# A change to a kernel

A Trainium2 kernel in raw Bass. Each change is traced through the code before it is run; then its result is given, and at the end why.

## The inputs

From the reference program:

~~~python
D_MODEL = 1024
BATCH = 1
SEQ = 256
DEPTH = 1
MIX_WIDTH = D_MODEL
ATTN_HEAD_DIM = 64
ATTN_WIDTH = MIX_WIDTH // 2
ATTN_HEADS = ATTN_WIDTH // ATTN_HEAD_DIM
RWKV_HEAD_DIM = 64
RWKV_WIDTH = MIX_WIDTH - ATTN_WIDTH
RWKV_HEADS = RWKV_WIDTH // RWKV_HEAD_DIM
DILATED_PATTERNS = ((128, 1), (512, 4), (2048, 16))
ATTN_BLOCK = 128
DECAY_LORA = 64
ICLR_LORA = 64
GATE_LORA = 128
N_EXPERTS = 32
TOP_K = 4
D_FF = D_MODEL
SWIGLU_LIMIT = 7.0
SWIGLU_ALPHA = 1.702
MOE_BLOCK = 256
RMS_EPS = 1e-5
GN_EPS = 64e-5
SHIFT_WIDTH = 3 * RWKV_WIDTH + DECAY_LORA + ICLR_LORA + GATE_LORA
IN_WIDTH = 3 * ATTN_WIDTH + SHIFT_WIDTH
kernel_name = "hybrid_dilated_attn_rwkv7_moe"
F32 = jnp.float32
_drawn_inputs = setup_inputs
def setup_inputs(seed: int = 0) -> dict:
    key = jax.random.key(seed)
    ks = jax.random.split(key, 24)
    L = DEPTH
    nrm = lambda k, shape, scale: jax.random.normal(k, shape, F32) * scale
    return {
        "x": nrm(ks[0], (BATCH, SEQ, D_MODEL), 1.0),
        "norm_mix_g": 1.0 + nrm(ks[1], (L, D_MODEL), 0.02),
        "w_in": nrm(ks[2], (L, D_MODEL, IN_WIDTH), D_MODEL ** -0.5),
        "shift_mu": jax.random.uniform(ks[3], (L, SHIFT_WIDTH), F32, 0.2, 0.8),
        "decay_w0": -0.6 + nrm(ks[4], (L, RWKV_WIDTH), 0.3),
        "w_decay_up": nrm(ks[5], (L, DECAY_LORA, RWKV_WIDTH), 0.1),
        "iclr_a0": nrm(ks[6], (L, RWKV_WIDTH), 0.1),
        "w_iclr_up": nrm(ks[7], (L, ICLR_LORA, RWKV_WIDTH), 0.1),
        "w_gate_lr_up": nrm(ks[8], (L, GATE_LORA, RWKV_WIDTH), GATE_LORA ** -0.5),
        "k_k": 0.85 + nrm(ks[9], (L, RWKV_WIDTH), 0.02),
        "k_a": 1.0 + nrm(ks[10], (L, RWKV_WIDTH), 0.02),
        "r_k": nrm(ks[11], (L, RWKV_HEADS, RWKV_HEAD_DIM), 0.1),
        "gn_w": 1.0 + nrm(ks[12], (L, RWKV_WIDTH), 0.02),
        "gn_b": nrm(ks[13], (L, RWKV_WIDTH), 0.01),
        "w_out": nrm(ks[14], (L, MIX_WIDTH, D_MODEL), MIX_WIDTH ** -0.5),
        "norm_ffn_g": 1.0 + nrm(ks[15], (L, D_MODEL), 0.02),
        "w_router": nrm(ks[16], (L, D_MODEL, N_EXPERTS), D_MODEL ** -0.5),
        "b_router": nrm(ks[17], (L, N_EXPERTS), 0.01),
        "w_gate_up": nrm(ks[18], (L, N_EXPERTS, D_MODEL, 2 * D_FF), D_MODEL ** -0.5),
        "b_gate_up": nrm(ks[19], (L, N_EXPERTS, 2 * D_FF), 0.01),
        "w_down": nrm(ks[20], (L, N_EXPERTS, D_FF, D_MODEL), D_FF ** -0.5),
        "b_down": nrm(ks[21], (L, N_EXPERTS, D_MODEL), 0.01),
        "norm_final_g": 1.0 + nrm(ks[22], (D_MODEL,), 0.02),
    }
def setup_inputs(seed=0):
    import zlib
    import numpy as np
    out = dict(_drawn_inputs(seed))
    spreads = {}
    factors = {'k_k': 6.081, 'b_gate_up': 8.0, 'b_down': 8.0, 'norm_final_g': 2.819}
    for name, (base, spread) in spreads.items():
        noise = np.random.default_rng([zlib.crc32(name.encode()), seed]).standard_normal(out[name].shape)
        drawn = base * np.exp(spread * noise) if base else spread * noise
        out[name] = __import__('jax').numpy.asarray(drawn.astype(out[name].dtype))
    for name, factor in factors.items():
        out[name] = (out[name] * factor).astype(out[name].dtype)
    return out
~~~

## The kernel

This version passes the check below. Parts that the changes do not touch are left out, as marked.

~~~python
from contextlib import ExitStack
import numpy as np
import concourse.bass as bass
from concourse import mybir
F32 = mybir.dt.float32
BF16 = mybir.dt.bfloat16
I32 = mybir.dt.int32
U32 = mybir.dt.uint32
ALU = mybir.AluOpType
ACT = mybir.ActivationFunctionType
AX = mybir.AxisListType
P = 128
D = 1024
SEQ = 256
NT = SEQ // P
KT = D // P
AW = 512
RW = 512
HD = 64
H = 8
FT = RW // P
LORA = 256
IN_W = 3 * AW + 3 * RW + LORA
CH = 64
NCH = SEQ // CH
LEVELS = 6
E = 32
TOPK = 4
FF = 1024
# ... lines 30 to 32 left out
CHUNK = 4096
RING = 6
# ... lines 35 to 44 left out
C_LEVEL = C_MASK4 + 4 * CH
C_A = C_LEVEL + LEVELS * CH
C_IOTA2, C_TRI, C_ONE, C_IOTA32, C_ECOL, C_J = 0, 128, 256, 384, 416, 417
C_B = 440
def shape_constants():
# ... lines 50 to 55 left out
    a[:, C_EYE2:C_EYE2 + HD] = np.tile(np.eye(HD), (2, 1))
# ... lines 57 to 61 left out
    for n, m in enumerate(masks):
        a[:, C_MASK4 + n * CH:C_MASK4 + (n + 1) * CH] = np.tile(m, (2, 1))
# ... lines 64 to 79 left out
def program(nc, x, g_mix, w_in, mu, w0, w_dec, a0, w_icl, w_gat, k_k, k_a, r_k, gn_w, gn_b, w_out, g_ffn, w_router,
            b_router, w_gu, b_gu, w_dn, b_dn, g_fin, const_a, const_bias, const_b, out):
    with ExitStack() as ctx:
# ... lines 83 to 86 left out
        ring = sb("ring", [P, RING, CHUNK])
        resid = sb("resid", [P, NT, D])
        arena = sb("arena", [P, 12, 1024])
        attn = sb("attn", [P, 3, 1024])
        stage = sb("stage", [P, 4, 1024])
# ... lines 92 to 94 left out
        ca = sb("ca", [P, C_A])
# ... lines 96 to 103 left out
        bank = [ctx.enter_context(nc.psum_tensor(f"bank{i}", [P, 512], F32)) for i in range(8)]
# ... lines 105 to 108 left out
        eye2 = ca[:, C_EYE2:C_EYE2 + HD]
        mask4 = ca[:, C_MASK4:C_MASK4 + 4 * CH]
        def level_mask(n):
            return ca[:, C_LEVEL + (n - 1) * CH:C_LEVEL + n * CH].unsqueeze(1).to_broadcast([P, H, CH])
        def blk(i, n=1):
            return arena[:, i:i + n, :].rearrange("p b c -> p (b c)")
        def tiles(ap):
            return ap.rearrange("p (f t) -> p f t", t=SEQ)
        B_R, B_S, B_I, B_X, B_KK, B_G, B_C, B_AR, B_A, B_K, B_V = 0, 1, 2, 3, 4, 5, 6, 7, 9, 10, 11
        rT, kT, vT = blk(B_R), blk(B_K), blk(B_V)
# ... lines 119 to 124 left out
        aT = blk(B_A)
        ar = blk(B_AR, 2).rearrange("p (f w t) -> p f w t", w=2, t=SEQ)
        xn = arena[:, B_R:B_R + 2, :]
        xT = stage[:, 0:2, :].rearrange("p b c -> p (b c)").rearrange("p (k t) -> p k t", t=SEQ)
        wlo = stage[:, 2:4, :].rearrange("p b c -> p (b c)").rearrange("p (k n) -> p k n", n=LORA)
        qA, kA = tiles(attn[:, 0, :]), tiles(attn[:, 1, :])
        vA = attn[:, 2, :].rearrange("p (t n) -> p t n", n=AW)
        slot = [ring[:, i, :].rearrange("p (k n) -> p k n", k=KT) for i in range(RING)]
        work = ring[:, 2:4, :].rearrange("p b c -> p (b c)")
# ... lines 134 to 143 stand in the diff
        wo = ring[:, 4:6, :].rearrange("p b c -> p (b c)").rearrange("p (m n) -> p m n", m=KT)
        sflat = stage[:, :, :].rearrange("p b c -> p (b c)")
        sc_s = [sflat[:, 384 * i:384 * i + 384] for i in range(2)]
# ... lines 147 to 155 stand in the diff
        state = attn[:, 2, :].rearrange("p (c f i) -> p c f i", c=NCH, f=FT)
        stmp = blk(B_R)[:, 0:FT * HD].rearrange("p (f i) -> p f i", f=FT)
        yc = blk(B_S)
        ysq = blk(B_R)
        xs = arena[:, B_R:B_R + 2, :]
        xsplit = attn[:, :, :].rearrange("p b c -> p (b c)").bitcast(BF16).rearrange("p (t s n) -> p t s n", t=NT, s=3)
        hT = stage[:, 0:2, :].rearrange("p b c -> p (b c)").rearrange("p (k t) -> p k t", t=SEQ)
# ... lines 163 to 171 stand in the diff
        m_p = mz[:, 4608:4672].bitcast(BF16).rearrange("p (t c) -> p t c", t=NT)
        m_sel = mz[:, 4672:4704].bitcast(BF16)
        rs = stage[:, 3, :]
# ... lines 175 to 195 left out
        names = ("id_in gm_in ca_in vec_in wlo_in up_in bias_in cb_in wo_in braw_in route_in gfin_in out_done "
                 "v_chain a_chain p_chain xn_done xt_pe xt_done vt_pe vt_done proj_pe zcopy zshift zpad0 tanh_done sgd_done "
                 "dec_pe icl_pe gat_pe sdec_done sicl_done gat_done exps_done sq_done ss_pe nrm_done bprod_done bsum_pe "
                 "bonus_done tilde_done tok_pe tok_done s_pe s_max e_done en_done et_pe et_done pv_pe attn_done "
# ... lines 200 to 206 stand in the diff
        s_x = [sem(f"x_in{t}") for t in range(NT)]
        s_win = [sem(f"win_in{i}") for i in range(RING)]
        s_ring = [sem(f"ring_in{i}") for i in range(RING)]
# ... lines 210 to 216 left out
        def expert_chunk(e, c):
            if c < 4:
                return w_gu[0, e].rearrange("(p c t) n -> c p (t n)", c=4, t=2)[c]
            return w_dn[0, e].rearrange("(h p t) n -> h p (t n)", h=2, t=4)[c - 4]
        @block.sync
        def _(sp):
            for t in range(NT):
                sp.dma_start(resid[:, t, :], x[0, P * t:P * t + P, :]).then_inc(s_x[t], 16)
            sp.dma_start(ca[:, 0:P], const_a[:, 0:P]).then_inc(s["id_in"], 16)
            sp.dma_start(gmix[:, :], g_mix[0].rearrange("(p k) -> p k", k=KT)).then_inc(s["gm_in"], 16)
            sp.dma_start(wlo, w_in[0].rearrange("(p k) n -> p k n", k=KT)[:, :, 3 * AW + 3 * RW:IN_W]).then_inc(s["wlo_in"], 16)
# ... lines 228 to 230 left out
            for src, n in rows:
                sp.dma_start(vrow[at:at + n, :], src.rearrange("(r c) -> r c", c=P)).then_inc(s["vec_in"], 16)
                at += n
            sp.dma_start(ca[:, P:C_A], const_a[:, P:C_A]).then_inc(s["ca_in"], 16)
            order = [3, 4, 5, 0, 1, 2]
            for c in range(RING):
                cols = slice(AW * order[c], AW * order[c] + AW)
                sp.dma_start(slot[c], w_in[0].rearrange("(p k) n -> p k n", k=KT)[:, :, cols]).then_inc(s_win[c], 16)
                if c == 0:
                    sp.dma_start(wlor_d[0:64, :], w_dec[0]).then_inc(s["up_in"], 16)
                    sp.dma_start(wlor_d[64:128, :], w_icl[0]).then_inc(s["up_in"], 16)
                    sp.dma_start(wgt[:, :], w_gat[0]).then_inc(s["up_in"], 16)
            sp.dma_start(cb[:, :], const_b).then_inc(s["cb_in"], 16)
# ... lines 244 to 260 stand in the diff
            for c in (4, 5):
                sp.dma_start(ring[:, c, :], expert_chunk(0, c)).then_inc(s_ring[c], 16)
            sp.wait_ge(s["items_done"], 1)
            n_items = sp.value_load(rint[0:1, ITEMS:ITEMS + 1], min_val=E, max_val=ITEMS)
            with sp.Fori(1, n_items) as i:
                e = sp.value_load(rint[0:1, bass.ds(i, 1)], min_val=0, max_val=E - 1)
                gu = w_gu[0, bass.ds(e, 1)].rearrange("e (p c t) n -> c p (e t n)", c=4, t=2)
                dn = w_dn[0, bass.ds(e, 1)].rearrange("e (h p t) n -> h p (e t n)", h=2, t=4)
                for c in range(RING):
                    sp.wait_ge(s_free[c], i)
                    sp.dma_start(ring[:, c, :], gu[c] if c < 4 else dn[c - 4]).then_inc(s_ring[c], 16)
            for t in range(NT):
                sp.wait_ge(s["fin_done"], t + 1)
                sp.dma_start(out[0, P * t:P * t + P, :], yout[:, t, :]).then_inc(s["out_done"], 16)
            sp.wait_ge(s["out_done"], 16 * NT)
        @block.tensor
        def _(pe):
            def mm(o, l, r, start=True, stop=True):
                return pe.matmul(o, l, r, start=start, stop=stop, skip_group_check=True)
            def model_transposes(src, ready, done):
                for u in range(4):
                    t, k0 = u // 2, 4 * (u % 2)
                    pe.wait_ge(ready, t + 1)
# ... lines 284 to 293 left out
            def project(u):
# ... lines 295 to 305 left out
                else:
                    w, c0 = (wlo, 0) if u == 0 else (slot[(u - 1) // 2], 2 * P * ((u - 1) % 2))
# ... lines 308 to 347 left out
            for n in range(8):
                arr, t = n // 2, n % 2
                if n >= 4:
                    pe.wait_ge(s["tok_done"], n - 3)
                for f in range(FT):
                    src = (tiles(vT)[:, f, :], ar[:, f, 0, :], tiles(aT)[:, f, :], tiles(kT)[:, f, :])[arr]
                    m = pe.transpose(bank[n % 4][:, P * f:P * f + P], src[:, P * t:P * t + P], ident)
                m.then_inc(s["tok_pe"], 1)
# ... lines 356 to 373 left out
            def values(f):
# ... lines 375 to 377 left out
                for t in range(NT):
                    for hh in range(2):
                        h = 2 * f + hh
                        c0 = P * t
# ... lines 382 to 384 left out
            pe.wait_ge(s["bonus_done"], 1)
            pe.wait_ge(s["nrm_done"], 2)
            pe.wait_ge(s["tok_done"], 8)
            scores(0)
            scores(1)
            for f in range(FT):
                turn(f)
                if f + 2 < FT:
                    scores(f + 2)
                values(f)
            pe.wait_ge(s["attn_done"], FT)
# ... lines 396 to 415 stand in the diff
                    pe.wait_ge(s["lml_done"], 2 * (lv - 2) + t + 1)
# ... lines 417 to 470 stand in the diff
                pe.wait_ge(s["gc_done"], cc // 2 + 1)
                if cc >= 2:
                    pe.wait_ge(s["st_done"], cc - 1)
                if cc < NCH - 1:
                    for h in range(H):
                        f, hr = h // 2, head_rows[h % 2]
# ... lines 477 to 480 left out
                for h in range(H):
                    f, hr = h // 2, head_rows[h % 2]
                    m = mm(bank[1][hr, HD * f:HD * f + HD], state[hr, cc - 1, f, :], gg[hr, f, CH * cc:CH * cc + CH])
                m.then_inc(s["yp_pe"], 1)
            def project_out(n, k0):
                t, half = n // 2, n % 2
# ... lines 487 to 494 left out
            pe.wait_ge(s["gc_done"], 2)
# ... lines 496 to 501 left out
            pe.wait_ge(s["mix_done"], 1)
            for n in range(4):
                project_out(n, FT).then_inc(s["wo_pe"], 1)
# ... lines 505 to 529 left out
            pe.wait_ge(s["svt_done"], 1)
# ... lines 531 to 534 left out
            mm(bank[4][0:1, SEQ:SEQ + ITEMS], cb[0:E, C_ECOL:C_ECOL + 1], oh).then_inc(s["col_pe"], 1)
# ... lines 536 to 540 left out
            def gather():
                for k in range(KT):
                    for n in range(6):
                        t, part = n // 3, n % 3
# ... lines 545 to 547 left out
            def scatter(done):
                for t in range(NT):
                    for half in range(2):
                        r0 = slice(SLOTS * half, SLOTS * half + SLOTS)
                        m = mm(y[2 * t + half][:, :], m_gt[r0, P * t:P * t + P], m_os[r0, :], False, False)
                m.then_inc(done, 1)
# ... lines 554 to 560 stand in the diff
                pe.wait_ge(s["xg_ready"], i + 1)
                pe.wait_ge(s["gt_done"], i + 1)
                for c in range(4):
                    pe.wait_ge(s_ring[c], 16 * i + 16)
                    for k in range(2):
                        for col, b in ((0, b_g), (FF, b_u)):
                            for half in range(2):
                                c0 = 2 * FF * k + col + 512 * half
                                m = mm(b[SLOTS * half:SLOTS * half + SLOTS, :], xg[:, 2 * c + k, :], ring[:, c, c0:c0 + 512],
                                       c == 0 and k == 0, False)
                    m.then_inc(s_free[c], 1)
                pe.wait_ge(s["sel_ready"], i + 1)
# ... lines 573 to 579 stand in the diff
                pe.wait_ge(s["p_ready"], i + 2)
                gather()
                pe.wait_ge(s["act_done"], i + 1)
                for t in range(4):
# ... lines 584 to 590 left out
                for h in range(2):
                    pe.wait_ge(s_ring[4 + h], 16 * i + 16)
                    for t in range(4):
                        for half in range(2):
                            m = mm(b_d[SLOTS * half:SLOTS * half + SLOTS, :], actT[:, t, SLOTS * h:SLOTS * h + SLOTS],
                                   ring[:, 4 + h, FF * t + 512 * half:FF * t + 512 * half + 512], h == 0 and t == 0, False)
# ... lines 597 to 603 stand in the diff
            scatter(s["scf_pe"])
        @block.scalar
        def _(act):
# ... lines 607 to 612 left out
            for t in range(NT):
# ... lines 614 to 616 left out
                act.activation(st[:, 2 + t:3 + t], st[:, t:t + 1], ACT.Sqrt, scale=1.0 / D, bias=st[:, 6:7]).then_inc(s["hsq_done"], 1)
            def copy_unit(u):
                act.wait_ge(s["proj_pe"], u + 1)
                if 2 <= u < 7:
                    act.wait_ge(s["zshift"], 2 * (u - 1))
                src = bank[u % 4][:, :].rearrange("p (j t) -> p j t", j=2)
                if u < 7:
                    act.copy(zpad[:, u % 2, :, 1:], src).then_inc(s["zcopy"], 1)
                elif u < 9:
                    act.mul(qA[:, 2 * (u - 7):2 * (u - 7) + 2, :], src, HD ** -0.5).then_inc(s["zcopy"], 1)
                elif u < 11:
                    act.copy(kA[:, 2 * (u - 9):2 * (u - 9) + 2, :], src).then_inc(s["zcopy"], 1)
                else:
                    act.copy(vA[:, u - 11, :], bank[u % 4][:, :]).then_inc(s["zcopy"], 1)
# ... lines 631 to 646 left out
            for j in range(2):
                act.wait_ge(s["gat_pe"], j + 1)
                act.copy(gT[:, 512 * j:512 * j + 512], bank[4 + j][:, :]).then_inc(s["gat_done"], 1)
# ... lines 650 to 660 left out
            for u in range(7, 13):
                copy_unit(u)
            for n in range(8):
# ... lines 664 to 673 stand in the diff
                if f >= 1:
                    act.wait_ge(s["et_pe"], h - 1)
                for j, (c0, n) in enumerate(((0, P), (P, SEQ))):
                    c = 16 + 2 * h + j
                    act.activation(sc_e[h % 2][:, c0:c0 + n], sc_s[h % 2][:, c0:c0 + n], ACT.Exp,
                                   bias=st[:, c:c + 1], accum_out=st[:, c + 16:c + 17]).then_inc(s["e_done"], 1)
            def et_copy(h):
# ... lines 681 to 683 left out
                act.copy(sc_t[h % 2], bank[h % 2][:, 0:3 * P]).then_inc(s["et_done"], 1)
            exps(0)
            exps(1)
            for f in range(FT):
                et_copy(2 * f)
                et_copy(2 * f + 1)
                if f + 1 < FT:
                    exps(2 * f + 2)
                    exps(2 * f + 3)
                act.wait_ge(s["pv_pe"], f + 1)
# ... lines 694 to 702 stand in the diff
                    if lv > 2:
                        act.wait_ge(s["d_pe"], 4 * (lv - 3) + 2 * t + 2)
                    act.copy(t1s[t], bank[2 + t][:, :].rearrange("p (h s) -> p h s", h=H)).then_inc(s["t1_done"], 1)
            for t in range(NT):
                act.wait_ge(s["mv_pe"], t + 1)
                act.copy(amv[:, t, :, 1, :], bank[2 + t][:, :].rearrange("p (h j) -> p h j", h=H)).then_inc(s["mv_done"], 1)
# ... lines 709 to 716 stand in the diff
                act.wait_ge(s["var_pe"], j + 1)
                act.activation(yT.rearrange("p f t -> p (f t)")[:, 512 * j:512 * j + 512], bank[6 + j][:, :], ACT.Sqrt,
                               bias=st[:, 7:8]).then_inc(s["sd_done"], 1)
            for t in range(NT):
                act.wait_ge(s["h_done"], 2 * t + 2)
                act.activation(blk(B_I), xs[:, t, :], ACT.Square, accum_out=st[:, 8 + t:9 + t]).then_inc(s["a_chain"], 1)
                act.wait_ge(s["a_chain"], 6 + t)
                act.activation(st[:, 10 + t:11 + t], st[:, 8 + t:9 + t], ACT.Sqrt, scale=1.0 / D, bias=st[:, 6:7]).then_inc(s["hsq_done"], 1)
            for part in range(3):
                for t in range(NT):
# ... lines 727 to 730 left out
                    else:
                        act.wait_ge(s["rem_done"], 2 * (part - 1) + t + 1)
                    act.copy(xsplit[:, t, part, :], xs[:, t, :] if part == 0 else xrem[:, t, :]).then_inc(s["split_done"], 1)
# ... lines 734 to 738 left out
            act.copy(svT, bank[7][0:E, :].rearrange("p (w t) -> p w t", w=2)).then_inc(s["svt_done"], 1)
            act.wait_ge(s["items_done"], 1)
            n_items = act.value_load(rint[0:1, ITEMS:ITEMS + 1], min_val=E, max_val=ITEMS)
            with act.Fori(0, n_items) as i:
# ... lines 743 to 745 left out
                act.copy(m_at, bank[7][:, :]).then_inc(s["at_done"], 1)
                act.wait_ge(s["gtt_pe"], i + 1)
                act.copy(m_gt, bank[4][:, 0:SEQ]).then_inc(s["gt_done"], 1)
                act.wait_ge(s["dn_pe"], i + 1)
                act.copy(m_os, bank[7][:, :]).then_inc(s["os_done"], 1)
            for t in range(NT):
                act.wait_ge(s["yfin_done"], 2 * t + 2)
                act.activation(stage[:, t, :], yout[:, t, :], ACT.Square, accum_out=st[:, 56 + t:57 + t]).then_inc(s["fsq_done"], 1)
                act.wait_ge(s["fsq_done"], 2 * t + 1)
# ... lines 755 to 793 stand in the diff
            def link(ins):
                ins.then_inc(s["v_chain"], 1)
                steps[0] += 1
                v.wait_ge(s["v_chain"], steps[0])
            def bc(col, n):
                return col.unsqueeze(2).to_broadcast([P, col.shape[1], n])
# ... lines 800 to 805 left out
            for t in range(NT):
                v.wait_ge(s["hsq_done"], t + 1)
                link(v.reciprocal(st[:, 4 + t:5 + t], st[:, 2 + t:3 + t]))
                v.tensor_scalar(xn[:, t, :], resid[:, t, :], st[:, 4 + t:5 + t], None, ALU.mult).then_inc(s["xn_done"], 1)
            def feature_major(dst, g, ready, done):
                for u in range(4):
                    t, k0 = u // 2, 4 * (u % 2)
                    v.wait_ge(ready, u + 1)
                    v.tensor_tensor(dst[:, k0:k0 + 4, P * t:P * t + P], bank[4 + u][:, :].rearrange("p (k t) -> p k t", k=4),
                                    bc(g[:, k0:k0 + 4], P), ALU.mult).then_inc(done, 1)
# ... lines 816 to 820 left out
            def shift(u):
                v.wait_ge(s["zcopy"], u + 1)
                z = zpad[:, u % 2, :, :]
                if u == 0:
                    dst, m0 = lora[:, :, :], 12
                else:
                    dst = tiles((rT, kT, vT)[(u - 1) // 2])[:, 2 * ((u - 1) % 2):2 * ((u - 1) % 2) + 2, :]
# ... lines 828 to 830 left out
                v.tensor_tensor(dst, z[:, :, 0:SEQ], z[:, :, 1:SEQ + 1], ALU.subtract).then_inc(s["zshift"], 1)
# ... lines 832 to 839 left out
            v.wait_ge(s["sdec_done"], FT)
# ... lines 841 to 857 left out
            v.wait_ge(s["sicl_done"], FT)
# ... lines 859 to 866 left out
            ins.then_inc(s["bprod_done"], 1)
            v.wait_ge(s["a_chain"], 5)
            link(v.tensor_tensor(aT, aT, kkT, ALU.mult))
            v.tensor_tensor(ar[:, :, 0, :], tiles(kkT), tiles(sw), ALU.mult).then_inc(s["tilde_done"], 1)
            v.tensor_tensor(aT, aT, pinv, ALU.mult).then_inc(s["tilde_done"], 1)
            v.wait_ge(s["bprod_done"], 1)
            v.tensor_tensor(kT, kT, pinv, ALU.mult).then_inc(s["tilde_done"], 1)
            v.tensor_tensor(ar[:, :, 1, :], tiles(rT), tiles(cum), ALU.mult).then_inc(s["tilde_done"], 1)
            v.wait_ge(s["bsum_pe"], 2)
            v.wait_ge(s["tilde_done"], 4)
            for j in range(2):
                ins = v.tensor_tensor(kkT[:, 512 * j:512 * j + 512], bank[4 + j][:, :], vT[:, 512 * j:512 * j + 512], ALU.mult)
            ins.then_inc(s["bonus_done"], 1)
            v.wait_ge(s["bias_in"], 16)
            def biased(f):
# ... lines 882 to 891 left out
                v.tensor_scalar(st[:, 16 + 4 * f:20 + 4 * f], st[:, 60:64], -1.0, None, ALU.mult).then_inc(s["s_max"], 1)
                v.wait_ge(s["s_max"], f + 1)
            def normalise(f):
                for hh in range(2):
# ... lines 896 to 899 left out
                    v.tensor_scalar(sc_e[hh][:, P:3 * P], sc_e[hh][:, P:3 * P], st[:, 67 + 2 * hh:68 + 2 * hh], None,
                                    ALU.mult).then_inc(s["en_done"], 1)
                v.wait_ge(s["en_done"], 2 * f + 2)
            for f in range(FT):
                biased(f)
# ... lines 905 to 910 stand in the diff
                    for j in range(2):
                        o = nm[t].rearrange("p (k r j) w s -> p k j r (w s)", k=2, j=2)[:, k, j]
# ... lines 913 to 933 stand in the diff
                v.wait_ge(s["gc_pe"], t + 1)
                for c in range(2):
                    ts = slice(P * t + CH * c, P * t + CH * c + CH)
                    b = bank[2 * t + c]
                    v.tensor_tensor(gg[:, :, ts], heads(b[:, 0:SEQ]), ar[:, :, 1, ts], ALU.add)
                    ins = v.tensor_copy(yT[:, :, ts], heads(b[:, SEQ:2 * SEQ]))
                ins.then_inc(s["gc_done"], 1)
# ... lines 941 to 949 left out
            for cc in range(1, NCH):
# ... lines 951 to 956 left out
                v.wait_ge(s["gc_done"], 2)
# ... lines 958 to 960 left out
            for j in range(2):
                v.wait_ge(s["mu_pe"], j + 1)
                v.tensor_tensor(yc[:, 512 * j:512 * j + 512], rows(yT)[:, 512 * j:512 * j + 512], bank[4 + j][:, :],
                                ALU.subtract).then_inc(s["yc_done"], 1)
# ... lines 965 to 971 left out
            v.tensor_tensor(rows(mixT[:, FT:KT, :]), yc, gT, ALU.mult).then_inc(s["mix_done"], 1)
            for t in range(NT):
                for half in range(2):
                    o = slice(512 * half, 512 * half + 512)
                    v.wait_ge(s["wo_pe"], 2 * t + half + 1)
                    v.tensor_tensor(xs[:, t, o], bank[2 * t + half][:, :], resid[:, t, o], ALU.add).then_inc(s["h_done"], 1)
            for t in range(NT):
                v.wait_ge(s["hsq_done"], 3 + t)
# ... lines 980 to 987 stand in the diff
                                 brt[:, :].unsqueeze(1).to_broadcast([P, NT, E]), ALU.add))
            for t in range(NT):
                link(v.max(mx8[:, t, :], lg[:, t, :]))
            v.tensor_scalar(st[:, 48:50], mx8[:, :, 0], -1.0, None, ALU.mult).then_inc(s["lg_done"], 1)
# ... lines 992 to 1041 left out
            v.tensor_scalar(rint[0:1, ITEMS:ITEMS + 1], bank[6][0:1, 64:65], float(E), None, ALU.add).then_inc(s["items_done"], 1)
# ... lines 1043 to 1112 left out
~~~

## The check

Each version is built for the chip and then run in the instruction-level simulator with its race detector on. The run must end, and the outputs must be finite and agree with the reference within bounds. A version can fail by a data race, a semaphore race, a deadlock, NaN or inf, wrong values, a read of memory that it has not written, or a refusal by the build. The simulator fills memory that was never written with NaN and refuses most reads of bytes that still belong to an earlier tile.

## Change 1, to the kernel above

~~~diff
--- before.py
+++ after.py
@@ -134,10 +134,15 @@
         amv = work[:, 0:2048].rearrange("p (t h w j) -> p t h w j", t=NT, h=H, w=2)
         btok = work[:, 2048:3072].rearrange("p (t n) -> p t n", t=NT)
         ktok = work[:, 3072:4096].rearrange("p (t n) -> p t n", t=NT)
-        vtok = work[:, 4096:5120].rearrange("p (t n) -> p t n", t=NT)
-        abias = work[:, 5120:7168].rearrange("p (h s) -> p h s", h=H)
-        ux = [work[:, 5120 + 1024 * g:6144 + 1024 * g].rearrange("p (h w s) -> p h w s", h=H, w=2) for g in range(NT)]
+        vtok = work[:, 4096:6144].rearrange("p (t c n) -> p t c n", t=NT, c=2)
+        uu = [work[:, 6144 + 512 * g:6656 + 512 * g].rearrange("p (h s) -> p h s", h=H) for g in range(NT)]
         low = [work[:, 7168 + 512 * g:7680 + 512 * g].rearrange("p (h s) -> p h s", h=H) for g in range(NT)]
+        apart = ring[:, 0:2, :].rearrange("p b c -> p (b c)")
+        heads_apart = apart[:, 0:4096].rearrange("p (j a f t) -> p j a f t", j=2, a=2, f=FT)
+        nzw = [apart[:, 0:4096].rearrange("p (c t h s) -> p t c h s", c=2, t=NT, h=H)[:, g] for g in range(NT)]
+        lml = [apart[:, 4096 + 1024 * g:5120 + 1024 * g].rearrange("p (h c s) -> p h c s", h=H, c=2) for g in range(NT)]
+        xx = [apart[:, 6144 + 1024 * g:7168 + 1024 * g].rearrange("p (h c s) -> p h c s", h=H, c=2) for g in range(NT)]
+        abias = blk(B_R, 2).rearrange("p (h s) -> p h s", h=H)
         mflat = mixT[:, :, :].rearrange("p k t -> p (k t)")
         wlor_d = mflat[:, 0:RW]
         wgt = mflat[:, RW:2 * RW]
@@ -147,9 +152,7 @@
         sc_e = [sflat[:, 768 + 384 * i:1152 + 384 * i] for i in range(2)]
         sc_t = [sflat[:, 1536 + 384 * i:1920 + 384 * i] for i in range(2)]
         nm = [sflat[:, 2048 * g:2048 * g + 2048].rearrange("p (h w s) -> p h w s", h=H, w=4) for g in range(NT)]
-        t1s = [blk(B_S)[:, 512 * g:512 * g + 512].rearrange("p (h s) -> p h s", h=H) for g in range(NT)]
-        lml = [blk(B_R)[:, 512 * g:512 * g + 512].rearrange("p (h s) -> p h s", h=H) for g in range(NT)]
-        nzw = [a.rearrange("p (h s) -> p h s", h=H) for a in (blk(B_I), attn[:, 0, :])]
+        t1s = [attn[:, 0, 512 * g:512 * g + 512].rearrange("p (h s) -> p h s", h=H) for g in range(NT)]
         gg = tiles(blk(B_X))
         yT = tiles(zpad[:, :, :, :].rearrange("p a b c -> p (a b c)")[:, 0:1024])
         tt = attn[:, 1, :].rearrange("p (c f j) -> p c f j", c=NCH, f=FT)
@@ -163,9 +166,10 @@
         gfin = stage[:, 2, :]
         xrem = arena[:, B_X:B_X + 2, :]
         yout = arena[:, B_R:B_R + 2, :]
-        braw = blk(B_AR, 3)
-        bsp = blk(B_K, 2).bitcast(BF16)[:, 0:3 * D]
-        bmid = stage[0:E, 0:2, :].rearrange("p b c -> p (b c)").bitcast(BF16)[:, 0:3 * D]
+        QB = 3 * D // 4
+        braw = mflat[:, 2 * RW:2 * RW + QB]
+        bpart = [sflat[:, o:o + QB // 2].bitcast(BF16) for o in (3072, 3072 + QB // 2, 2304)]
+        bsp = blk(B_K, 2).bitcast(BF16)[:, 0:4 * QB].rearrange("p (q n) -> p q n", q=4)
         mz = blk(B_I, 5)
         m_g, m_u, m_t, m_s, m_a, m_at, m_os, m_xg = (mz[:, 512 * i:512 * i + 512] for i in range(8))
         m_gt, m_g2 = mz[:, 4096:4352], mz[:, 4352:4608].rearrange("p (t c) -> p t c", t=NT)
@@ -200,7 +204,7 @@
                  "gram_pe nm_done low_done ux_done lml_done t1_pe t1_done d_pe mv_pe mv_done zw_pe zw_done gc_pe gc_done qu_pe qu_done "
                  "st_pe st_done yp_pe y_done mu_pe yc_done ysq_done var_pe sd_done mix_done wo_pe h_done "
                  "xs_done ht_pe ht_done lg_pe lg_done ex_done pick_done rank_pe slot_done extra_done start_pe oh_done svt_pe "
-                 "svt_done col_pe col_done items_done split_done bsp_done rem_done hsq_done "
+                 "svt_done col_pe col_done items_done split_done bsplit_done bsp_in zero_done apart_done rem_done hsq_done "
                  "p_ready ga_pe xg_ready sel_ready gu_pe gm_done sg_done act_done tr_pe at_done g2_ready gtt_pe gt_done dn_pe os_done "
                  "sc_pe scf_pe fsq_done fin_done yfin_done um_done t_done").split()
         s = {n: sem(n) for n in names}
@@ -244,17 +248,24 @@
             sp.dma_start(gffn[:, :], g_ffn[0].rearrange("(p k) -> p k", k=KT)).then_inc(s["cb_in"], 16)
             sp.dma_start(wrt[:, :, :], w_router[0].rearrange("(p k) e -> p k e", k=KT)).then_inc(s["route_in"], 16)
             sp.dma_start(brt[:, :], b_router[0:1, :].to_broadcast([P, E])).then_inc(s["route_in"], 16)
-            sp.wait_ge(s["proj_pe"], 9)
-            sp.dma_start(abias, const_bias.rearrange("p (h s) -> p h s", h=H)).then_inc(s["bias_in"], 16)
-            for c in (0, 1):
-                sp.dma_start(ring[:, c, :], expert_chunk(0, c)).then_inc(s_ring[c], 16)
+            for q in range(4):
+                sp.dma_start(braw[E * q:E * q + E, 0:512], b_gu[0][:, 512 * q:512 * q + 512]).then_inc(s["braw_in"], 16)
+                sp.dma_start(braw[E * q:E * q + E, 512:QB], b_dn[0][:, 256 * q:256 * q + 256]).then_inc(s["braw_in"], 16)
             sp.wait_ge(s["proj_pe"], 13)
             sp.dma_start(wo, w_out[0].rearrange("(m p) n -> p m n", p=P)).then_inc(s["wo_in"], 16)
-            sp.wait_ge(s["gc_done"], 2)
-            sp.dma_start(braw[0:E, 0:2 * FF], b_gu[0]).then_inc(s["braw_in"], 16)
-            sp.dma_start(braw[0:E, 2 * FF:3 * FF], b_dn[0]).then_inc(s["braw_in"], 16)
+            sp.wait_ge(s["tilde_done"], 4)
+            sp.dma_start(abias, const_bias.rearrange("p (h s) -> p h s", h=H)).then_inc(s["bias_in"], 16)
+            sp.wait_ge(s["bsplit_done"], 1)
+            sp.wait_ge(s["tok_pe"], 8)
+            sp.wait_ge(s["apart_done"], 4)
+            sp.wait_ge(s["bonus_done"], 1)
+            for part in range(3):
+                for q in range(4):
+                    sp.dma_start(bsp[E * part:E * part + E, q, :], bpart[part][E * q:E * q + E, :]).then_inc(s["bsp_in"], 16)
+            sp.wait_ge(s["zw_pe"], 2)
+            sp.dma_start(ring[:, 1, :], expert_chunk(0, 1)).then_inc(s_ring[1], 16)
             sp.wait_ge(s["qu_done"], 2)
-            for c in (2, 3):
+            for c in (0, 2, 3):
                 sp.dma_start(ring[:, c, :], expert_chunk(0, c)).then_inc(s_ring[c], 16)
             sp.dma_start(gfin, g_fin.unsqueeze(0).to_broadcast([P, D])).then_inc(s["gfin_in"], 16)
             sp.wait_ge(s["wo_pe"], 4)
@@ -396,20 +407,20 @@
             pe.wait_ge(s["et_done"], H)
             chunk_rows = [slice(CH * c, CH * c + CH) for c in range(2)]
             head_rows = [slice(HD * j, HD * j + HD) for j in range(2)]
+            pe.wait_ge(s["apart_done"], 4)
             for t in range(NT):
                 for k in range(2):
                     if t:
                         pe.wait_ge(s["nm_done"], 2 * k + 2)
                     for f in (2 * k, 2 * k + 1):
-                        for c in range(2):
-                            ts = slice(P * t + CH * c, P * t + CH * c + CH)
-                            cr, c0 = chunk_rows[c], 4 * CH * (f % 2)
-                            for lhs, o in ((tiles(aT), c0), (tiles(kT), c0 + 2 * CH)):
-                                for j in range(2):
-                                    m = mm(bank[2 * k + j][cr, o:o + 2 * CH], lhs[head_rows[j], f, ts], ar[head_rows[j], f, :, ts])
+                        ts = [slice(P * t + CH * c, P * t + CH * c + CH) for c in range(2)]
+                        for a in range(2):
+                            o = 4 * CH * (f % 2) + 2 * CH * a
                             for j in range(2):
-                                m = mm(bank[4 + 2 * t + j][cr, CH * f:CH * f + CH], ar[head_rows[j], f, 0, ts],
-                                       tiles(aT)[head_rows[j], f, ts])
+                                for c, cr in enumerate(chunk_rows):
+                                    mm(bank[2 * k + j][cr, o:o + 2 * CH], heads_apart[:, j, a, f, ts[c]], ar[:, f, :, ts[c]])
+                        for c, cr in enumerate(chunk_rows):
+                            m = mm(bank[4 + t][cr, P * f:P * f + P], ar[:, f, 0, ts[c]], heads_apart[:, :, 0, f, ts[c]])
                     m.then_inc(s["gram_pe"], 1)
             for lv in range(2, LEVELS + 1):
                 for t in range(NT):
@@ -417,54 +428,60 @@
                     pe.wait_ge(s["nm_done"], 8)
                     pe.wait_ge(s["ux_done"], 2 * t + 2 if lv == 2 else 4 * (lv - 2) + 2 * t + 2)
                     for h in range(H):
-                        for cr in chunk_rows:
-                            m = mm(bank[2 + t][cr, CH * h:CH * h + CH], lml[t][cr, h, :], ux[t][cr, h, 0, :])
+                        for c, cr in enumerate(chunk_rows):
+                            m = mm(bank[2 + t][cr, CH * h:CH * h + CH], lml[t][:, h, c, :], uu[t][:, h, :])
                     m.then_inc(s["t1_pe"], 1)
                 for t in range(NT):
                     pe.wait_ge(s["t1_done"], 2 * (lv - 2) + t + 1)
-                    pe.wait_ge(s["low_done"], 4)
+                    pe.wait_ge(s["low_done"], 2)
                     for h in range(H):
                         b, c0 = bank[4 + 2 * t + h // 4], 2 * CH * (h % 4)
-                        for cr in chunk_rows:
-                            m = mm(b[cr, c0:c0 + CH], ux[t][cr, h, 1, :], t1s[t][cr, h, :])
+                        for c, cr in enumerate(chunk_rows):
+                            m = mm(b[cr, c0:c0 + CH], xx[t][:, h, c, :], t1s[t][:, h, :])
                         if lv < LEVELS:
-                            for cr in chunk_rows:
-                                m = mm(b[cr, c0 + CH:c0 + 2 * CH], t1s[t][cr, h, :], ux[t][cr, h, 1, :])
+                            for c, cr in enumerate(chunk_rows):
+                                m = mm(b[cr, c0 + CH:c0 + 2 * CH], t1s[t][:, h, :], xx[t][:, h, c, :])
                         if h % 4 == 3:
                             m.then_inc(s["d_pe"], 1)
             for t in range(NT):
                 for h in range(H):
-                    for cr in chunk_rows:
-                        m = mm(bank[2 + t][cr, HD * h:HD * h + HD], nm[t][cr, h, 2, :], vtok[cr, t, HD * h:HD * h + HD])
+                    for c, cr in enumerate(chunk_rows):
+                        m = mm(bank[2 + t][cr, HD * h:HD * h + HD], nm[t][:, h, 2, :], vtok[:, t, c, HD * h:HD * h + HD])
                 m.then_inc(s["mv_pe"], 1)
             for t in range(NT):
                 pe.wait_ge(s["mv_done"], t + 1)
                 pe.wait_ge(s["ux_done"], 22 + 2 * t)
                 for h in range(H):
-                    for cr in chunk_rows:
-                        m = mm(bank[4 + 2 * t + h // 4][cr, P * (h % 4):P * (h % 4) + P], ux[t][cr, h, 0, :], amv[cr, t, h, :, :])
+                    for c, cr in enumerate(chunk_rows):
+                        m = mm(bank[4 + 2 * t + h // 4][cr, P * (h % 4):P * (h % 4) + P], xx[t][:, h, c, :], amv[:, t, h, :, :])
                 m.then_inc(s["zw_pe"], 1)
             for t in range(NT):
-                pe.wait_ge(s["zw_done"], 2 * t + 2)
+                pe.wait_ge(s["zw_done"], 4 * t + 4)
                 pe.wait_ge(s["mv_done"], 2)
-                for h in range(H):
-                    f, hr = h // 2, head_rows[h % 2]
-                    for c, cr in enumerate(chunk_rows):
-                        mm(bank[2 * t + c][hr, CH * f:CH * f + CH], nzw[t][cr, h, 0:HD], nm[t][cr, h, 1, :])
-                    for c, cr in enumerate(chunk_rows):
-                        mm(bank[2 * t + c][hr, SEQ + CH * f:SEQ + CH * f + CH], vtok[cr, t, HD * h:HD * h + HD], nm[t][cr, h, 3, :], True, False)
-                    for c, cr in enumerate(chunk_rows):
-                        m = mm(bank[2 * t + c][hr, SEQ + CH * f:SEQ + CH * f + CH], nzw[t][cr, h, HD:2 * HD], nm[t][cr, h, 1, :], False, True)
+                for c in range(2):
+                    b = bank[2 * t + c]
+                    for f in range(FT):
+                        for j, hr in enumerate(head_rows):
+                            mm(b[hr, CH * f:CH * f + CH], nzw[t][:, c, 2 * f + j, 0:HD], nm[t][:, 2 * f + j, 1, :])
+                        for j, hr in enumerate(head_rows):
+                            h = 2 * f + j
+                            mm(b[hr, SEQ + CH * f:SEQ + CH * f + CH], vtok[:, t, c, HD * h:HD * h + HD], nm[t][:, h, 3, :], True, False)
+                        for j, hr in enumerate(head_rows):
+                            m = mm(b[hr, SEQ + CH * f:SEQ + CH * f + CH], nzw[t][:, c, 2 * f + j, HD:2 * HD], nm[t][:, 2 * f + j, 1, :], False, True)
                 m.then_inc(s["gc_pe"], 1)
-                for h in range(H):
-                    f, hr, hc = h // 2, head_rows[h % 2], slice(HD * h, HD * h + HD)
-                    for c, cr in enumerate(chunk_rows):
-                        b = bank[4 + 2 * t + c]
-                        if 0 < 2 * t + c < NCH - 1:
-                            m = mm(b[hr, HD * f:HD * f + HD], nzw[t][cr, h, 0:HD], btok[cr, t, hc])
-                        if 2 * t + c < NCH - 1:
-                            mm(b[hr, SEQ + HD * f:SEQ + HD * f + HD], ktok[cr, t, hc], vtok[cr, t, hc], True, False)
-                            m = mm(b[hr, SEQ + HD * f:SEQ + HD * f + HD], btok[cr, t, hc], nzw[t][cr, h, HD:2 * HD], False, True)
+                for c in range(2):
+                    b = bank[4 + 2 * t + c]
+                    if 2 * t + c == NCH - 1:
+                        break
+                    for f in range(FT):
+                        hs = [(hr, 2 * f + j, slice(HD * (2 * f + j), HD * (2 * f + j) + HD)) for j, hr in enumerate(head_rows)]
+                        if 2 * t + c:
+                            for hr, h, hc in hs:
+                                mm(b[hr, HD * f:HD * f + HD], nzw[t][:, c, h, 0:HD], btok[:, t, hc])
+                        for hr, h, hc in hs:
+                            mm(b[hr, SEQ + HD * f:SEQ + HD * f + HD], ktok[:, t, hc], vtok[:, t, c, hc], True, False)
+                        for hr, h, hc in hs:
+                            m = mm(b[hr, SEQ + HD * f:SEQ + HD * f + HD], btok[:, t, hc], nzw[t][:, c, h, HD:2 * HD], False, True)
                 m.then_inc(s["qu_pe"], 1)
             for cc in range(1, NCH):
                 pe.wait_ge(s["qu_done"], cc // 2 + 1)
@@ -554,7 +571,7 @@
             pe.wait_ge(s["split_done"], 6)
             pe.wait_ge(s["p_ready"], 1)
             gather()
-            pe.wait_ge(s["bsp_done"], 1)
+            pe.wait_ge(s["bsp_in"], 16 * 12)
             pe.wait_ge(s["items_done"], 1)
             n_items = pe.value_load(rint[0:1, ITEMS:ITEMS + 1], min_val=E, max_val=ITEMS)
             with pe.Fori(0, n_items) as i:
@@ -573,7 +590,7 @@
                 for col, b in ((0, b_g), (FF, b_u)):
                     for half in range(2):
                         m = mm(b[SLOTS * half:SLOTS * half + SLOTS, :], m_sel[0:3 * E, :],
-                               bsp[0:3 * E, col + 512 * half:col + 512 * half + 512], False, True)
+                               bsp[0:3 * E, col // 512 + half, 0:512], False, True)
                 m.then_inc(s["gu_pe"], 1)
                 pe.wait_ge(s["os_done"], i + 1)
                 scatter(s["sc_pe"])
@@ -597,7 +614,7 @@
                     m.then_inc(s_free[4 + h], 1)
                 for half in range(2):
                     m = mm(b_d[SLOTS * half:SLOTS * half + SLOTS, :], m_sel[0:3 * E, :],
-                           bsp[0:3 * E, 2 * FF + 512 * half:2 * FF + 512 * half + 512], False, True)
+                           bsp[0:3 * E, 2 * half:2 * half + 2, 512:QB], False, True)
                 m.then_inc(s["dn_pe"], 1)
             pe.wait_ge(s["os_done"], n_items + 1)
             pe.wait_ge(s["gt_done"], n_items + 1)
@@ -664,10 +681,16 @@
                 arr, t = n // 2, n % 2
                 act.wait_ge(s["tok_pe"], n + 1)
                 src = bank[n % 4][:, :]
-                dst = (vtok[:, t, :], amv[:, t, :, 0, :], btok[:, t, :], ktok[:, t, :])[arr]
-                if arr == 1:
-                    src = src.rearrange("p (h j) -> p h j", h=H)
-                act.copy(dst, src).then_inc(s["tok_done"], 1)
+                if arr == 0:
+                    act.wait_ge(s["zero_done"], 2)
+                    for c in range(2):
+                        cr = slice(CH * c, CH * c + CH)
+                        ins = act.copy(vtok[cr, t, c, :], src[cr, :])
+                elif arr == 1:
+                    ins = act.copy(amv[:, t, :, 0, :], src.rearrange("p (h j) -> p h j", h=H))
+                else:
+                    ins = act.copy((btok, ktok)[arr - 2][:, t, :], src)
+                ins.then_inc(s["tok_done"], 1)
             def exps(h):
                 f = h // 2
                 act.wait_ge(s["s_max"], f + 1)
@@ -694,9 +717,7 @@
                 act.copy(mixT[:, f, :], bank[2 + f % 2][:, 0:SEQ]).then_inc(s["attn_done"], 1)
             for t in range(NT):
                 act.wait_ge(s["gram_pe"], 2 * t + 2)
-                for j in range(2):
-                    act.copy(low[t].rearrange("p (f j) s -> p j f s", j=2)[:, j], bank[4 + 2 * t + j][:, 0:FT * CH].rearrange(
-                        "p (f s) -> p f s", f=FT)).then_inc(s["low_done"], 1)
+                act.copy(low[t], bank[4 + t][:, :].rearrange("p (h s) -> p h s", h=H)).then_inc(s["low_done"], 1)
             for lv in range(2, LEVELS + 1):
                 for t in range(NT):
                     act.wait_ge(s["t1_pe"], 2 * (lv - 2) + t + 1)
@@ -709,8 +730,10 @@
             for t in range(NT):
                 act.wait_ge(s["zw_pe"], t + 1)
                 for j in range(2):
-                    act.mul(nzw[t][:, 4 * j:4 * j + 4, :], bank[4 + 2 * t + j][:, :].rearrange("p (h s) -> p h s", h=4),
-                            -1.0).then_inc(s["zw_done"], 1)
+                    for c in range(2):
+                        cr = slice(CH * c, CH * c + CH)
+                        act.mul(nzw[t][cr, c, 4 * j:4 * j + 4, :], bank[4 + 2 * t + j][cr, :].rearrange("p (h s) -> p h s", h=4),
+                                -1.0).then_inc(s["zw_done"], 1)
             act.wait_ge(s["yc_done"], 2)
             act.activation(ysq, yc, ACT.Square).then_inc(s["ysq_done"], 1)
             for j in range(2):
@@ -755,39 +778,44 @@
                 act.activation(st[:, 58 + t:59 + t], st[:, 56 + t:57 + t], ACT.Sqrt, scale=1.0 / D, bias=st[:, 6:7]).then_inc(s["fsq_done"], 1)
         @block.gpsimd
         def _(pool):
-            for lv in range(2, LEVELS + 1):
-                for t in range(NT):
-                    pool.wait_ge(s["low_done"], 2 * t + 2)
-                    n = 2 * (lv - 2) + t
-                    if n == 0:
-                        pool.wait_ge(s["tilde_done"], 4)
-                        pool.wait_ge(s["bprod_done"], 1)
-                    if n >= 2:
-                        pool.wait_ge(s["t1_pe"], n - 1)
-                    pool.tensor_tensor(lml[t], low[t], level_mask(lv), ALU.mult).then_inc(s["lml_done"], 1)
-            pool.wait_ge(s["braw_in"], 32)
-            raw = braw[0:E, :]
             steps = [0]
             def link(ins):
                 ins.then_inc(s["p_chain"], 1)
                 steps[0] += 1
                 pool.wait_ge(s["p_chain"], steps[0])
-            link(pool.tensor_copy(bsp[0:E, :], raw))
-            link(pool.tensor_tensor(raw, raw, bsp[0:E, :], ALU.subtract))
-            link(pool.tensor_copy(bmid, raw))
-            link(pool.tensor_tensor(raw, raw, bmid, ALU.subtract))
-            link(pool.tensor_copy(bsp[E:2 * E, :], bmid))
-            pool.tensor_copy(bsp[2 * E:3 * E, :], raw).then_inc(s["bsp_done"], 1)
-            pool.wait_ge(s["bsp_done"], 1)
-            for part in range(2):
+            pool.wait_ge(s["braw_in"], 16 * 8)
+            pool.wait_ge(s["proj_pe"], 1)
+            link(pool.tensor_copy(bpart[0], braw))
+            link(pool.tensor_tensor(braw, braw, bpart[0], ALU.subtract))
+            link(pool.tensor_copy(bpart[1], braw))
+            link(pool.tensor_tensor(braw, braw, bpart[1], ALU.subtract))
+            pool.tensor_copy(bpart[2], braw).then_inc(s["bsplit_done"], 1)
+            pool.wait_ge(s["proj_pe"], 5)
+            pool.memset(apart, 0.0).then_inc(s["zero_done"], 1)
+            pool.wait_ge(s["proj_pe"], 9)
+            pool.memset(work[:, 4096:6144], 0.0).then_inc(s["zero_done"], 1)
+            pool.wait_ge(s["zero_done"], 2)
+            for a, (src, ready) in enumerate(((aT, 2), (kT, 3))):
+                pool.wait_ge(s["tilde_done"], ready)
+                for j in range(2):
+                    r = slice(HD * j, HD * j + HD)
+                    pool.tensor_copy(heads_apart[r, j, a, :, :], tiles(src)[r, :, :]).then_inc(s["apart_done"], 1)
+                    pool.wait_ge(s["apart_done"], 2 * a + j + 1)
+            for lv in range(2, LEVELS + 1):
                 for t in range(NT):
-                    pool.wait_ge(s["split_done"], 2 * part + t + 1)
-                    if part == 0 and t == 0:
-                        pool.wait_ge(s["mix_done"], 1)
-                    if part:
-                        pool.wait_ge(s["rem_done"], t + 1)
-                    pool.tensor_tensor(xrem[:, t, :], xs[:, t, :] if part == 0 else xrem[:, t, :], xsplit[:, t, part, :],
-                                       ALU.subtract).then_inc(s["rem_done"], 1)
+                    pool.wait_ge(s["low_done"], t + 1)
+                    n = 2 * (lv - 2) + t
+                    if n >= 2:
+                        pool.wait_ge(s["t1_pe"], n - 1)
+                    for c in range(2):
+                        cr = slice(CH * c, CH * c + CH)
+                        ins = pool.tensor_tensor(lml[t][cr, :, c, :], low[t][cr, :, :],
+                                                 ca[cr, C_LEVEL + (lv - 1) * CH:C_LEVEL + lv * CH].unsqueeze(1).to_broadcast(
+                                                     [CH, H, CH]), ALU.mult)
+                        if c == 0:
+                            link(ins)
+                    ins.then_inc(s["lml_done"], 1)
+                    pool.wait_ge(s["lml_done"], n + 1)
         @block.vector
         def _(v):
             steps = [0]
@@ -905,6 +933,8 @@
                 normalise(f)
             v.wait_ge(s["attn_done"], FT)
             v.wait_ge(s["pv_pe"], FT)
+            v.wait_ge(s["bsp_in"], 16 * 12)
+            v.wait_ge(s["zero_done"], 1)
             for t in range(NT):
                 for k in range(2):
                     v.wait_ge(s["gram_pe"], 2 * t + k + 1)
@@ -913,21 +943,30 @@
                         v.tensor_tensor(o, bank[2 * k + j][:, :].rearrange("p (r x) -> p r x", r=2),
                                         mask4.unsqueeze(1).to_broadcast([P, 2, 4 * CH]), ALU.mult).then_inc(s["nm_done"], 1)
                 v.wait_ge(s["nm_done"], 4 * t + 4)
-                v.wait_ge(s["low_done"], 2 * t + 2)
-                link(v.tensor_tensor(ux[t][:, :, 1, :], low[t], level_mask(1), ALU.mult))
-                eye = eye2.unsqueeze(1).to_broadcast([P, H, CH])
-                v.tensor_tensor(ux[t][:, :, 1, :], eye, ux[t][:, :, 1, :], ALU.subtract).then_inc(s["ux_done"], 1)
-                v.tensor_tensor(ux[t][:, :, 0, :], eye, nm[t][:, :, 0, :], ALU.subtract).then_inc(s["ux_done"], 1)
+                v.wait_ge(s["low_done"], t + 1)
+                link(v.tensor_tensor(uu[t], low[t], level_mask(1), ALU.mult))
+                for c in range(2):
+                    cr = slice(CH * c, CH * c + CH)
+                    ins = v.tensor_tensor(xx[t][cr, :, c, :], eye2[cr, :].unsqueeze(1).to_broadcast([CH, H, CH]), uu[t][cr, :, :],
+                                          ALU.subtract)
+                ins.then_inc(s["ux_done"], 1)
+                v.tensor_tensor(uu[t], eye2.unsqueeze(1).to_broadcast([P, H, CH]), nm[t][:, :, 0, :], ALU.subtract).then_inc(s["ux_done"], 1)
             for lv in range(2, LEVELS + 1):
                 for t in range(NT):
                     v.wait_ge(s["ux_done"], 4 if lv == 2 else 4 * (lv - 2) + 2 * t + 2)
+                    v.wait_ge(s["d_pe"], 4 * (lv - 2) + 2 * t + 2)
                     for j in range(2):
-                        v.wait_ge(s["d_pe"], 4 * (lv - 2) + 2 * t + 2)
-                        u2 = ux[t][:, 4 * j:4 * j + 4, :, :].rearrange("p h w s -> p h (w s)")
-                        d2 = bank[4 + 2 * t + j][:, :].rearrange("p (h x) -> p h x", h=4)
-                        if lv == LEVELS:
-                            u2, d2 = u2[:, :, 0:CH], d2[:, :, 0:CH]
-                        v.tensor_tensor(u2, u2, d2, ALU.subtract).then_inc(s["ux_done"], 1)
+                        hs = slice(4 * j, 4 * j + 4)
+                        d2 = bank[4 + 2 * t + j][:, :].rearrange("p (h w s) -> p h w s", h=4, w=2)
+                        if lv < LEVELS:
+                            v.tensor_tensor(uu[t][:, hs, :], uu[t][:, hs, :], d2[:, :, 0, :], ALU.subtract)
+                        for c in range(2):
+                            cr, w = slice(CH * c, CH * c + CH), 1
+                            old = xx[t][cr, hs, c, :]
+                            if lv == LEVELS:
+                                old, w = uu[t][cr, hs, :], 0
+                            ins = v.tensor_tensor(xx[t][cr, hs, c, :], old, d2[cr, :, w, :], ALU.subtract)
+                        ins.then_inc(s["ux_done"], 1)
             def heads(ap):
                 return ap.rearrange("p (f t) -> p f t", f=FT)
             for t in range(NT):
@@ -980,8 +1019,14 @@
                 link(v.reciprocal(st[:, 12 + t:13 + t], st[:, 10 + t:11 + t]))
                 v.tensor_scalar(xs[:, t, :], xs[:, t, :], st[:, 12 + t:13 + t], None, ALU.mult).then_inc(s["xs_done"], 1)
             v.wait_ge(s["cb_in"], 32)
-            v.wait_ge(s["bsp_done"], 1)
             feature_major(hT, gffn, s["ht_pe"], s["ht_done"])
+            for part in range(2):
+                for t in range(NT):
+                    v.wait_ge(s["split_done"], 2 * part + t + 1)
+                    if part:
+                        v.wait_ge(s["rem_done"], t + 1)
+                    v.tensor_tensor(xrem[:, t, :], xs[:, t, :] if part == 0 else xrem[:, t, :], xsplit[:, t, part, :],
+                                    ALU.subtract).then_inc(s["rem_done"], 1)
             v.wait_ge(s["lg_pe"], 1)
             v.wait_ge(s["route_in"], 32)
             link(v.tensor_tensor(lg, bank[4][:, 0:2 * E].rearrange("p (t e) -> p t e", t=NT),
~~~

### Trace

1. Hunks in order.
 - Views: `vtok` becomes `work` 4096..6143 with a chunk index; `uu` takes 6144..7167; `apart` is ring slots 0 and 1, holding `heads_apart`/`nzw` (0..4095), `lml` (4096..6143) and `xx` (6144..8191); `abias` moves to arena blocks 0-1.
 - `t1s` moves to `attn[:, 0]`; `braw` to `mflat` 1024..1791; `bpart` to stage 3072, 3456 and 2304; `bsp` has four column groups.
 - Names: `bsp_done` leaves; `bsplit_done`, `bsp_in`, `zero_done`, `apart_done` enter.
 - Sync: DMA order and waits. PE: full 128-row contractions, `low` in banks 4 and 5. Bias matmul indices.
 - Scalar: half copies of `vtok` and `nzw`, one whole copy of `low` per t. Pool: split, memsets, copies, level masks. Vector: `uu`/`xx` updates and the `xrem` subtraction.

2. Do the memsets hit weights still being read? Unit 0 uses `wlo`; units 1-2 use slot 0, 3-4 slot 1, 5-6 slot 2, 7-8 slot 3. `proj_pe` 5 frees slots 0-1 before `memset(apart)`, and 9 frees slot 3 before `memset(work[:, 4096:6144])`. `wlo` is stage 2048..4095, and the split waits for `proj_pe` 1. These close.

3. Bias path. `QB` = 768. Eight DMAs give 128, matching `16 * 8`. `bpart` spans 3072..3455, 3456..3839 and 2304..2687; `sc_t` ends at 2303, so no overlap. `braw` starts above `wgt` (512..1023); attention writes `mixT` 0..1023; the later `mixT[:, FT:KT]` write follows vector's `bsp_in` 192. Twelve DMAs give 192, waited for in full. `bsp` covers 1536 words from block 10, over `kT` and half of `vT`. Their last readers are the transposes (`tok_pe` 8), Pool (`apart_done` 4) and the bonus multiply (`bonus_done` 1); all three are awaited. `nm[1]` overwrites `bpart` only after vector's `bsp_in` wait.

4. Bias indices. Gate columns read groups 0,1; `col` = 1024 gives groups 2,3. Down reads `2 * half:2 * half + 2, 512:QB`, which is 2 x 256 = 512 columns in b_dn order. They match the DMA layout.

5. `abias` overwrites blocks 0 and 1 after `tilde_done` 4. The fourth product is the last printed read of `rT`. The aliases in lines 119-124 and the destination of the bprod product are left out; no printed line reads these blocks between that point and `bias_in`. `stmp` and `yc` come later.

6. Does any queue cycle? Sync waits for `proj_pe` 13, `tilde_done` 4, `bsplit_done`, `tok_pe` 8, `apart_done` 4, `bonus_done`. Pool needs braw DMAs issued before all of these, then `proj_pe` 1, 5, 9, then `tilde_done` 2 and 3. Scalar copies units 7 to 12 before needing `zero_done` 2, so `proj_pe` 9 is reachable. Vector reaches `bias_in` after the tildes. No cycle in the printed lines.

7. Gram. `heads_apart` is (j a f t) = 2·2·4·256 = 4096. Head j fills only rows 64j..64j+63; other rows are zero. For f = 1, a = 1, o = 384, the old kT column. `low` for f = 3 goes to columns 384..511, ordered by j: h·64 + s. t = 0 uses bank 4, t = 1 bank 5. D for t = 0 then writes 4 and 5, and `low_done` 2 orders it behind both scalar copies. `apart_done` 4 covers the operand.

8. Inversion counts. Setup gives `ux_done` 4, each level adds 4: level 2 yields 6 and 8, level 6 yields 22 and 24, matching `22 + 2 * t`. `d_pe` adds 2 per t. `t1_pe` n-1 orders the rewrite of `lml[t]` after its read one level earlier, number n-2. The level-6 update writes `uu - d2[..., 0]` into `xx`, and zw uses that as the old U. The off-half zeros of `lml` and `xx` come from the memset.

9. The unmarked `uu` write precedes the marked `xx` write on the same VectorE queue, whose engine instructions the Trainium skill's PSUM page calls strict FIFO; the DRAIN holds the next start. `bonus_done` and `gc_done` signal pairs the same way. Next-level reads wait for `ux_done` 4(lv-2)+2t+2, which covers the read-after-write.

10. Is there a hazard where setup reads `uu` for both `xx` halves and then overwrites it with no wait? This is write-after-read on one VectorE queue. By the skill's VectorE page the next op does not start until the pipe is empty, and its stale-data warning concerns a read after a write. The write therefore follows the reads; what a stricter detector would say is a residual risk.

11. `nzw` is (c t h s): chunk 0 is columns 0..2047 rows 0..63, chunk 1 columns 2048..4095 rows 64..127. The zero halves left by `heads_apart` coincide: j = 0 filled rows 0..63 of the first half. Scalar rewrites every nonzero half: four ops per t, `zw_done` 4t+4. Full contractions see only zeros times finite written data: `nm`, `btok`, `ktok`, `amv` are written on all 128 rows.

12. PSUM accumulation in gc, bank 0, f = 0: start for j = 0 and for j = 1 lie in different quadrants, then both accumulate. The PSUM page makes `first_mm` clear bank x quadrants written, so neither clears the other; the next f starts after both finish. In qu, t = 1 stops at c = 1, leaving `m` from c = 0 for the increment.

13. Ring refills. Slot 1 waits for `zw_pe` 2, past the last reads of `lml` and `xx`. Slots 0, 2, 3 wait for `qu_done` 2, past `nzw`, `vtok`, `btok`. Slots 4, 5 keep their wait.

14. `xrem` on vector: `rem_done` reaches 1, 2, 3, 4. Scalar's part 1 waits for 1, 2 and part 2 for 3, 4; vector's part 1 waits for `split_done` 3, 4. This alternates without a cycle, and `hT` no longer needs a wait because stage 0-1 hosts no `bmid`.

15. Operands: halves start at partition 0 or 64 on input and output alike; Pool touches only SBUF; bsp DMAs are bf16 to bf16 without a cast. No allocation grows.

16. No fault is certain. The riskiest new access is the early `bsp` DMA over live `kT` and `vT`, closed by `tok_pe` 8, `apart_done` 4 and `bonus_done` 1. Next come the hidden aliases under `abias` and the unguarded `uu` overwrite, either of which would appear as a data race. The forecast is a pass.

Verdict before the run: it passes the check (chance of passing: 77 in 100).

### Result

The version failed with a data race.

~~~text
RaceCondition: Single-core race (core 0)
WRITE(ring) without proper synchronization with prior op READ(ring) which is DVE instruction #129, but this WRITE is only synchronized with DVE instructions through #128.
Prior Instruction I-2309 : DVE TensorTensor wait:S[v_chain]>=23 out=[dt.float32@ring_set+6144:[[24576, 64], [128, 8], [1, 64]]] in=[dt.float32@ca_set+640:[[1344, 64], [0, 8], [1, 64]], dt.float32@ring_set+14336:[[24576, 64], [1, 512]]] op=AluOpType.subtract 
Current Instruction I-2311 : DVE TensorTensor out=[dt.float32@ring_set+14336:[[24576, 128], [1, 512]]] in=[dt.float32@ca_set+640:[[1344, 128], [0, 8], [1, 64]], dt.float32@stage_set:[[4096, 128], [256, 8], [1, 64]]] op=AluOpType.subtract  update:S[ux_done]++1
~~~

## Trying a fix

Steps 10 and 16 name this hazard. I-2309, DVE #129, is the `c` = 0 read of `uu[0]` (14336 = 8192 + 6144); I-2311 overwrites it, synchronized only through #128, the linked product. The overwrite needs a wait on `ux_done`, which the `c` = 1 read already raises to `2 * t + 1`.

~~~diff
--- before.py
+++ after.py
@@ -951,4 +951,5 @@
                                           ALU.subtract)
                 ins.then_inc(s["ux_done"], 1)
+                v.wait_ge(s["ux_done"], 2 * t + 1)
                 v.tensor_tensor(uu[t], eye2.unsqueeze(1).to_broadcast([P, H, CH]), nm[t][:, :, 0, :], ALU.subtract).then_inc(s["ux_done"], 1)
             for lv in range(2, LEVELS + 1):
~~~

The waits are for 1 and 3, each reached by the second half's subtraction in the same queue, so both reads precede the overwrite and no cycle arises. No increment changes, so the later counts 4, 22 and 24 stand. The level updates write `uu` without reading it again in that turn, and level 6 only reads it. The remaining risk is a fault after this point that the early stop hid, such as an alias in a left-out line. Chance of passing: 84 in 100.

The patched version passed the check.

The pass confirms that the wait supplies the order the detector asked for, and that no later fault was hidden; the patched version was not run on a chip. The patch supplies the missing order with a real completion wait and keeps the whole change. By the held rule applied below, a chip already starts the `uu[t]` overwrite only after the `c` = 1 subtraction has finished, so there the wait adds no order; what it changes is that a semaphore, which the check follows, now states that order. The printed level loop shows no second place to mend.

## Why change 1 failed

The rule comes from the message: for this race detector, queue order alone does not order a Vector compute op's write after an earlier Vector compute op's read; a wait or an explicit drain has to cover the read. The kernel before the change had no such overlap: after its link it rewrote `ux[t][:, :, 1, :]` in place and then wrote `ux[t][:, :, 0, :]`.

On a chip. By the held rule on the Trainium skill's VectorE page, the overwrite starts only after all earlier Vector instructions finish, since its first SBUF input starts in quadrant 0 and that of the `c` = 1 op in quadrant 2.

The trace in hindsight. Step 10 went wrong. It asked exactly the right question, whether setup "reads `uu` for both `xx` halves and then overwrites it with no wait", and closed it with the DRAIN. The check includes a race detector, so the question was which wait covers the reads. The code's habit of `link` and of waits such as `v.wait_ge(s["nm_done"], 4 * t + 4)` between dependent Vector ops pointed the same way.

The VectorE page's DRAIN section also says that a next op that is not held starts earlier. Steps 9 and 10 both overstated the DRAIN; the held rule had to be applied, and here it does give the order on the chip.

Step 9's own conclusion stands, because the level loop's reads wait for `ux_done`. Step 16 left this pair as a residual risk behind the `abias` aliases, though the unwaited overwrite is there in plain print and needs no left-out line to be seen. Those aliases are no fault: the patched version keeps them unchanged and passes.

To carry over. When a buffer is split or repacked so that an op now overwrites what the preceding ops on the same VectorE queue read, find the semaphore wait or the explicit drain that covers the last of those reads. For this race detector queue order alone does not order such a pair, even where the held rule makes the chip safe.
